# A change to a kernel

A Trainium2 kernel in Tile. Each change is traced through the code before it is run; then its result is given, and at the end why.

## The inputs

From the reference program:

~~~python
D_MODEL = 1024
BATCH = 1
SEQ = 512
DEPTH = 1
CHUNK = 64
D_MIX = D_MODEL
D_RNN = D_MIX // 2
RNN_BLOCKS = 8
RNN_BLOCK = D_RNN // RNN_BLOCKS
CONV_WIDTH = 4
RG_C = 8.0
N_HEADS = 8
HEAD_DIM = 64
D_ATTN = N_HEADS * HEAD_DIM
IDX_HEADS = 8
IDX_DIM = 64
TOPK_KEYS_MAX = 256
Q_BLOCK = 128
N_EXPERTS = 32
TOPK_EXPERTS = 4
D_FF = D_MODEL
SWIGLU_ALPHA = 1.702
SWIGLU_LIMIT = 7.0
MOE_BLOCK = 256
EPS = 1e-6
IN_SPLITS = [D_RNN, D_RNN, D_ATTN, D_ATTN, D_ATTN, IDX_HEADS * IDX_DIM, IDX_DIM, IDX_HEADS]
D_IN = sum(IN_SPLITS)
kernel_name = "hybrid_rglru_dsa_moe_adaln"
_drawn_inputs = setup_inputs
def setup_inputs(seed: int = 0) -> dict:
    key = jax.random.key(seed)
    ks = jax.random.split(key, 26)
    f32 = jnp.float32
    L = DEPTH
    def nrm(k, shape, scale):
        return jax.random.normal(k, shape, f32) * scale
    a_c = jax.random.uniform(ks[12], (L, D_RNN), f32, 0.81, 0.998)
    sig = a_c ** (1.0 / RG_C)
    return {
        "x": nrm(ks[0], (BATCH, SEQ, D_MODEL), 1.0),
        "c": nrm(ks[1], (BATCH, D_MODEL), 1.0),
        "w_ada": nrm(ks[2], (L, D_MODEL, 6 * D_MODEL), 0.5 * D_MODEL ** -0.5),
        "b_ada": nrm(ks[3], (L, 6 * D_MODEL), 0.02),
        "norm1_g": 1.0 + nrm(ks[4], (L, D_MODEL), 0.02),
        "w_in": nrm(ks[5], (L, D_MODEL, D_IN), D_MODEL ** -0.5),
        "conv_w": nrm(ks[6], (L, CONV_WIDTH, D_RNN), CONV_WIDTH ** -0.5),
        "conv_b": nrm(ks[7], (L, D_RNN), 0.02),
        "w_rg_a": nrm(ks[8], (L, RNN_BLOCKS, RNN_BLOCK, RNN_BLOCK), RNN_BLOCK ** -0.5),
        "b_rg_a": nrm(ks[9], (L, D_RNN), 0.02),
        "w_rg_x": nrm(ks[10], (L, RNN_BLOCKS, RNN_BLOCK, RNN_BLOCK), RNN_BLOCK ** -0.5),
        "b_rg_x": nrm(ks[11], (L, D_RNN), 0.02),
        "lru_lambda": jnp.log(sig) - jnp.log1p(-sig),
        "q_norm_g": 1.0 + nrm(ks[13], (L, HEAD_DIM), 0.02),
        "k_norm_g": 1.0 + nrm(ks[14], (L, HEAD_DIM), 0.02),
        "kidx_norm_g": 1.0 + nrm(ks[15], (L, IDX_DIM), 0.02),
        "rg_out_g": 1.0 + nrm(ks[16], (L, D_RNN), 0.02),
        "attn_out_g": 1.0 + nrm(ks[17], (L, D_ATTN), 0.02),
        "w_out": nrm(ks[18], (L, D_MIX, D_MODEL), D_MIX ** -0.5),
        "norm2_g": 1.0 + nrm(ks[19], (L, D_MODEL), 0.02),
        "w_router": nrm(ks[20], (L, D_MODEL, N_EXPERTS), D_MODEL ** -0.5),
        "b_router": nrm(ks[21], (L, N_EXPERTS), 0.01),
        "w1": nrm(ks[22], (L, N_EXPERTS, D_MODEL, 2 * D_FF), D_MODEL ** -0.5),
        "b1": nrm(ks[23], (L, N_EXPERTS, 2 * D_FF), 0.02),
        "w2": nrm(ks[24], (L, N_EXPERTS, D_FF, D_MODEL), D_FF ** -0.5),
        "b2": nrm(ks[25], (L, N_EXPERTS, D_MODEL), 0.02),
    }
def setup_inputs(seed=0):
    import zlib
    import numpy as np
    out = dict(_drawn_inputs(seed))
    spreads = {}
    factors = {'norm1_g': 3.487,
     'conv_b': 3.69,
     'b_rg_a': 8.0,
     'b_rg_x': 8.0,
     'q_norm_g': 8.0,
     'k_norm_g': 8.0,
     'kidx_norm_g': 4.812,
     'rg_out_g': 8.0,
     'attn_out_g': 8.0,
     'norm2_g': 3.954,
     'b_router': 7.618,
     'b1': 8.0,
     'b2': 43.744}
    for name, (base, spread) in spreads.items():
        noise = np.random.default_rng([zlib.crc32(name.encode()), seed]).standard_normal(out[name].shape)
        drawn = base * np.exp(spread * noise) if base else spread * noise
        out[name] = __import__('jax').numpy.asarray(drawn.astype(out[name].dtype))
    for name, factor in factors.items():
        out[name] = (out[name] * factor).astype(out[name].dtype)
    return out
~~~

## The kernel

This version passes the check below. Parts that the changes do not touch are left out, as marked.

~~~python
from contextlib import ExitStack
from functools import partial
import concourse.bass as bass
import concourse.tile as tile
from concourse import mybir
from concourse._compat import with_exitstack
F32 = mybir.dt.float32
F32R = mybir.dt.float32r
BF = mybir.dt.bfloat16
I32 = mybir.dt.int32
AF = mybir.ActivationFunctionType
OP = mybir.AluOpType
AX = mybir.AxisListType
PSUM = bass.MemoryType.PSUM
DRAM = bass.MemoryType.DRAM
S, D, H, HD, E, FF = 512, 1024, 8, 64, 32, 1024
NT = S // 128
KD = D // 128
EPS = 1e-6
NEG = -1.0e30
GONE = -3.0e38
LIMIT = 7.0
GLU_MAX = 6.9999532
CAP = 128
ARENA = 191
SLOT = 16
MAGIC = float(0x5F1FFFF9)
def at(ap, off, dims):
    return bass.AP(tensor=ap.tensor, offset=ap.offset + off, ap=dims)
@with_exitstack
def layer(ctx, tc, x, c, w_ada, b_ada, norm1_g, w_in, conv_w, conv_b, w_rg_a, b_rg_a, w_rg_x, b_rg_x,
# ... lines 32 to 34 left out
    V, A, T, G = nc.vector, nc.scalar, nc.tensor, nc.gpsimd
    dbg = dbg or {}
    def dump(name, t):
        if name in dbg:
            nc.gpsimd.dma_start(dbg[name], t)
    const = ctx.enter_context(tc.tile_pool(name="const", bufs=1))
    dram = ctx.enter_context(tc.tile_pool(name="dram", bufs=1, space=DRAM))
    psp = ctx.enter_context(tc.tile_pool(name="psp", bufs=1, space=PSUM))
    base = (nc.sbuf_usable_end - ARENA * 1024) // 1024 * 1024
    views = {}
    h2_d = dram.tile([S, D], F32, name="h2_d")
    mod_d = dram.tile([4, D], F32, name="mod_d")
    out_rows = out[0]
    bk = [psp.tile([128, 512], F32, name=f"bank{i}") for i in range(8)]
    turn = {}
    def bank(*which):
        n = turn[which] = turn.get(which, -1) + 1
        return bk[which[n % len(which)]]
    def mem(kb, *shape, dt=F32):
        n = 1
        for d in shape:
            n *= d
        key = (kb, n, dt)
        if key not in views:
            assert kb * 1024 % 32 == 0 and kb * 1024 + n * (2 if dt == BF else 4) <= nc.sbuf_usable_end - base
            views[key] = nc.alloc_sbuf_tensor_at(f"mem{len(views)}", [128, n], dt, offset=base + int(kb * 1024)).ap()
        v = views[key]
        if len(shape) > 1:
            names = "abcd"[:len(shape)]
            v = v.rearrange(f"p ({' '.join(names)}) -> p {' '.join(names)}", **dict(zip(names, shape)))
        return v
    def pair(kb, blocks, n, per, src):
        step = per * n / 256
        raw = [mem(kb + step * j, per, n) for j in range(blocks // per)]
        for j, t in enumerate(raw):
            src(t, slice(j * per, j * per + per))
        return raw, [mem(kb + step * j, per, n, dt=F32R) for j in range(blocks // per)]
    R = [SLOT * i for i in range(7)]
# ... lines 73 to 83 left out
    kih, kil = mem(157.75, S, dt=F32R), mem(159.75, S, dt=F32R)
    kds = mem(161.75, S)
    rls = [mem(165.75 + 2 * j, S) for j in range(2)]
    masks = mem(169.75, 1280)
    mask = [masks[:, 64 * i * (i + 1):64 * (i + 1) * (i + 2)] for i in range(NT)]
    kh = mem(141.625, H, S, dt=F32R)
    kl = mem(161.75, 4, S, dt=F32R)
    qT = mem(174.75, H, S, dt=F32R)
    Ps = [mem(121.125 + 2 * j, S) for j in range(4)]
    PTs = [mem(129.125 + 2 * j, 4, 128) for j in range(4)]
    part = mem(R[6], NT, D)
    g1r = mem(157.75, D)
    A2r, sh2r = [mem(140.5 + 4 * j, D) for j in range(2)]
    sqB = mem(137.125, 512)
    jp = mem(187, 128, dt=I32)
    G.iota(jp, pattern=[[1, 128]], base=0, channel_multiplier=-1)
    ident = const.tile([128, 128], F32)
    V.tensor_scalar(ident, jp, 0.0, None, op0=OP.is_equal)
    later = const.tile([128, 128], BF)
    V.tensor_scalar(later, jp, 0.0, None, op0=OP.is_gt)
    onesb = const.tile([128, 128], BF)
    V.memset(onesb, 1.0)
    ones = const.tile([128, 32], F32)
    V.memset(ones, 1.0)
    slots = const.tile([128, 128], BF)
    G.iota(slots, pattern=[[1, 128]], base=0, channel_multiplier=0, allow_small_or_imprecise_dtypes=True)
    tok = const.tile([128, NT], F32)
    G.iota(tok, pattern=[[128, NT]], base=0, channel_multiplier=1, allow_small_or_imprecise_dtypes=True)
    fold = const.tile([128, E], F32)
    V.tensor_add(fold, ident[:, 0:32], ident[:, 32:64])
    V.tensor_add(fold, fold, ident[:, 64:96])
    V.tensor_add(fold, fold, ident[:, 96:128])
    def rstd_of(ss, n, name, t=None):
        if t is None:
            t = const.tile([128, 3, ss.shape[-1]], F32, name=name, tag=name, bufs=2)
        v, y, q = t[:, 0], t[:, 1], t[:, 2]
        V.tensor_scalar(v, ss, 1.0 / n, EPS, op0=OP.mult, op1=OP.add)
        yi = y.bitcast(I32)
        V.tensor_scalar(yi, v.bitcast(I32), 1, None, op0=OP.logical_shift_right)
        V.tensor_scalar(yi, yi, -1.0, MAGIC, op0=OP.mult, op1=OP.add)
        for a, b in ((0.703952253, 0.703952253 * 2.38924456), (0.5, 1.5), (0.5, 1.5)):
            V.scalar_tensor_tensor(q, y, -a, v, op0=OP.mult, op1=OP.mult)
            V.tensor_mul(q, q, y)
            V.scalar_tensor_tensor(y, q, b, y, op0=OP.add, op1=OP.mult)
        return y
    def hilo(hi, lo, src, sub=None):
        A.copy(hi, src)
        (sub or V).tensor_sub(lo, src, hi)
    def mm3(p, ah, al, bh, bl, k, n):
        T.matmul(p, ah, bh, start=(k == 0), stop=False)
        T.matmul(p, al, bh, start=False, stop=False)
        T.matmul(p, ah, bl, start=False, stop=(k == n - 1))
    for i in range(NT):
        nc.sync.dma_start(xn[:, i], x[0, i * 128:(i + 1) * 128, :])
    cc = const.tile([128, KD], F32)
    nc.scalar.dma_start(cc, at(c, 0, [[KD, 128], [1, KD]]))
    wa_v = w_ada[0].rearrange("(p k) n -> p k n", k=KD)
    wi_v = w_in[0].rearrange("(k p) n -> p k n", k=KD)
    ada = [mem(R[3 + j], 4, D) for j in range(4)]
    def load_ada(v, k, n):
        t = ada[2 * (1 - v) + k // 4]
        nc.sync.dma_start(t[:, k % 4:k % 4 + n], wa_v[:, k:k + n, v * D:(v + 1) * D])
    load_ada(1, 0, 4)
    load_ada(1, 4, 4)
# ... lines 148 to 159 left out
    def load_vki(t, ks):
        nc.sync.dma_start(t[:, :, 0:256], wi_v[:, ks, 2304:2560])
        nc.sync.dma_start(t[:, :, 256:328], wi_v[:, ks, 3072:3144])
    def load_in(kb, c0, n=512):
        return pair(kb, KD, n, 2, lambda t, ks: nc.sync.dma_start(t, wi_v[:, ks, c0:c0 + n]))
    def part_of(t, a, b):
        return [v[:, :, a:b] for v in t[0]], [v[:, :, a:b] for v in t[1]]
    ss = const.tile([128, NT], F32)
# ... lines 168 to 183 left out
    svt = const.tile([128, 67], F32)
# ... lines 185 to 188 left out
    cs = const.tile([128, KD], F32)
    A.activation(cs, cc, AF.Tanh, scale=0.5)
    V.scalar_tensor_tensor(cs, cs, 1.0, cc, op0=OP.add, op1=OP.mult)
# ... lines 192 to 203 left out
    A1 = const.tile([128, KD], F32)
    B1 = const.tile([128, KD], F32)
# ... lines 206 to 222 left out
    coef = const.tile([128, 4], F32)
    A.activation(coef, svt[:, 28:32], AF.Exp, scale=-1.0)
    A.activation(coef, coef, AF.Ln, bias=1.0)
    V.tensor_scalar(coef, coef, -4.0, None, op0=OP.mult)
    npiece = [0]
    def split_in(raw, low, sub=None):
        npiece[0] += 1
        hi = mem(whi_at[(npiece[0] + 1) % 2], KD, raw[0].shape[2], dt=F32R)
        for q in range(4):
            hilo(hi[:, 2 * q:2 * q + 2], low[q], raw[q], sub)
        return hi, lambda k: low[k // 2][:, k % 2]
    def tok_piece(t, evac, sub=None):
        n = t[0][0].shape[2]
        hi, lo = split_in(*t, sub)
        for i in range(NT):
            p = bank(0, 1)
            sl = slice(i * 128, (i + 1) * 128)
            for k in range(KD):
                mm3(p[:, :n], hh[:, k, sl], hl[:, k, sl], hi[:, k, :], lo(k), k, KD)
            evac(i, p)
    def ch_piece(t, evac, b0, sub=None):
        hi, lo = split_in(*t, sub)
        for b in range(2):
            p = bank(0, 1)
            sl = slice(b * 128, (b + 1) * 128)
            for k in range(KD):
                mm3(p, hi[:, k, sl], lo(k)[:, sl], hh[:, k, :], hl[:, k, :], k, KD)
            evac(b0 + b, p)
    def halves(piece, t, evac, sub=None):
        for a in range(2):
            piece(part_of(t, 256 * a, 256 * a + 256), *evac(a), sub)
    def ev_vki(i, p):
        A.copy(zv[:, i, 256:512], p[:, 0:256])
        A.copy(kiwi[:, i, :], p[:, 256:328])
    def ev_tok(z, c0):
        return lambda i, p: A.copy(z[:, i, c0:c0 + 256], p[:, :256])
    def ev_qi(b, p):
        a, o = 2 * b, 2 * b + 1
        A.copy(qiT[0:64, a, :], p[0:64])
        V.tensor_sub(qiT[64:128, a, :], p[0:64], qiT[0:64, a, :])
        A.copy(qiT[64:128, o, :], p[64:128])
        V.tensor_sub(qiT[0:64, o, :], p[64:128], qiT[64:128, o, :])
    def ev_xr(b, p):
        A.copy(xrp[:, b, 3:], p)
    def ev_xg(b, p):
        A.copy(gx[:, b, :], p)
    hi, lo = split_in(*w_vki)
    ps = [bk[j] for j in (0, 1, 4, 5)]
# ... lines 271 to 282 left out
    ssk = const.tile([128, NT], F32)
# ... lines 284 to 291 left out
    A.activation(kih, p, AF.Copy, scale=gki)
    V.scalar_tensor_tensor(kil, p, gki, kih, op0=OP.mult, op1=OP.subtract)
    wis = const.tile([128, NT, H], F32)
# ... lines 295 to 312 left out
    m8s = [[const.tile([128, 8], F32, name=f"m8{i}{j}") for j in range(2)] for i in range(1, NT)]
    def select(i, r):
        sc, m8 = mask[i], m8s[i - 1][r % 2]
        V.max(m8, sc)
        V.match_replace(sc, m8, sc, GONE)
        if r == 15:
            V.tensor_scalar(sc, sc, 0.5 * GONE, NEG, op0=OP.is_gt, op1=OP.mult)
# ... lines 320 to 322 left out
    def load_bd():
        G.memset(bd, 0.0)
        for g, w in enumerate((w_rg_a, w_rg_x)):
            for s in range(2):
                nc.sync.dma_start(bd[s * 64:(s + 1) * 64, g, :, s * 64:(s + 1) * 64],
                                    w[0, s::2].rearrange("b i j -> i b j"))
    rg_u, rg_m = mem(174.75, 4, S), mem(182.75, 4, S)
    def rg_in(b):
# ... lines 331 to 337 left out
        A.activation(m, pr, AF.Tanh, scale=0.5, bias=bra(b))
        A.activation(pi, pi, AF.Tanh, scale=0.5, bias=brx(b))
        V.scalar_tensor_tensor(u, pi, 1.0, u, op0=OP.add, op1=OP.mult)
        A.activation(a, m, AF.Exp, scale=coef[:, b:b + 1], bias=coef[:, b:b + 1])
        A.activation(m, m, AF.Tanh, scale=coef[:, b:b + 1], bias=coef[:, b:b + 1])
        A.activation(pr, a, AF.Square)
        V.scalar_tensor_tensor(m, pr, 1.0, m, op0=OP.add, op1=OP.mult)
    def rg_out():
        A.activation(rg_m, rg_m, AF.Sqrt, scale=-0.25)
        A.activation(gx, gx, AF.Gelu_apprx_tanh)
        for b in range(4):
            G.tensor_mul(rg_u[:, b], rg_u[:, b], rg_m[:, b])
            V.tensor_tensor_scan(yR[:, b], xrp[:, b, 3:], rg_u[:, b], 0.0, OP.mult, OP.add)
            G.tensor_mul(yR[:, b], gx[:, b], yR[:, b])
    nld = [0]
    ats = (174.75, 182.75), (R[3], R[3] + 8, 157.75)
    def modulate(st):
        va, vb = ((2, 4), (3, 5))[st]
        brow, rowf, n2row = [mem(R[4] + 2 * j, 512) for j in range(3)]
        for u, v in enumerate((va, vb)):
            nc.sync.dma_start(brow[64 * u:64 * u + 64, :], at(b_ada, v * D, [[512, 2], [0, 32], [1, 512]]))
        if st == 0:
            nc.sync.dma_start(n2row[64:128, :], at(norm2_g, 0, [[512, 2], [0, 32], [1, 512]]))
        p = bank(7)
        for k in range(KD):
            nld[0] += 1
            t = mem(ats[st][nld[0] % len(ats[st])], 2, D)
            nc.sync.dma_start(t, wa_v[:, k].rearrange("p (v n) -> p v n", v=6)[:, va:vb + 1:vb - va])
            for g in range(4):
                T.matmul(p[32 * g:32 * g + 32, :], cs32[:, k, :], t[:, g // 2, 512 * (g % 2):512 * (g % 2) + 512],
                         start=(k == 0), stop=(k == KD - 1))
        V.tensor_add(rowf, p, brow)
        if st == 0:
            V.scalar_tensor_tensor(rowf[64:128, :], rowf[64:128, :], 1.0, n2row[64:128, :], op0=OP.add, op1=OP.mult)
        nc.sync.dma_start(mod_d[2 * st:2 * st + 2, :].rearrange("v (h n) -> (v h) n", h=2), rowf[0:128:32, :])
    for i in range(1, NT):
        scores(i)
# ... lines 375 to 378 left out
    load_bd()
    w_xg = load_in(R[2], 512)
    halves(ch_piece, w_xr, lambda a: (ev_xr, 2 * a), G)
    w_k = load_in(R[0], 1536)
    modulate(1)
    for b in range(4):
        rg_in(b)
    halves(ch_piece, w_xg, lambda a: (ev_xg, 2 * a), G)
    rg_out()
    brt = const.tile([128, E], F32)
    nc.scalar.dma_start(brt, at(b_router, 0, [[0, 128], [1, E]]))
    nc.scalar.dma_start(wrt, w_router[0].rearrange("(p k) e -> p k e", k=KD))
    b1t = const.tile([96, 2 * FF], BF)
    b1f = mem(174.75, 2 * FF)
    for j in range(3):
        nc.scalar.dma_start(b1f[32 * j:32 * j + 32], b1[0])
    b1o = b1f[0:96].rearrange("p (f two) -> p f two", two=2)[:, :, 1]
    G.tensor_scalar(b1o, b1o, 1.0, None, op0=OP.add)
    G.tensor_copy(b1t, b1f[0:96])
    for j in range(1, 3):
        for q in range(j, 3):
            c = slice(32 * q, 32 * q + 32)
            G.tensor_sub(b1f[c], b1f[c], b1t[c])
            G.tensor_copy(b1t[c], b1f[c])
    w_v = load_in(R[1], 2048, 256)
    dump("gx", gx)
    dump("xr", xrp)
    dump("yR", yR)
    def norm_heads(z, name, kb, tmp):
        sa = const.tile([128, NT * H], F32, name="sa" + name)
        for i in range(NT):
            sq = tmp[i % 2].rearrange("p (h d) -> p h d", h=H)
            A.activation(sq, z[:, i].rearrange("p (h d) -> p h d", h=H), AF.Square)
            V.reduce_sum(sa[:, i * H:(i + 1) * H], sq, axis=AX.X)
        return rstd_of(sa, HD, name, mem(kb, 3, NT * H)).rearrange("p (i h) -> p i h", i=NT)
    def prep_k(pr, r):
        k2 = mem(R[4] + 8 + 4 * (pr % 2), NT, 2, 2, HD)
        for i in range(NT):
            z = zk[:, i, pr * 128:(pr + 1) * 128].rearrange("p (h d) -> p h d", h=2)
            V.tensor_mul(k2[:, i], z[:, :, None, :].to_broadcast([128, 2, 2, HD]),
                         r[:, i, 2 * pr:2 * pr + 2, None, None].to_broadcast([128, 2, 2, HD]))
        for s in range(2):
            a = slice(64 * s, 64 * s + 64)
            p = bank(4, 5)
            for i in range(NT):
                T.transpose(p[:, i * 128:(i + 1) * 128], k2[:, i, s].rearrange("p a d -> p (a d)"), ident)
            A.activation(kh[:, 2 * pr + s, :], p, AF.Copy, scale=gk)
            V.scalar_tensor_tensor(kl[a, pr, :], p[a], gk[a], kh[a, 2 * pr + s, :], op0=OP.mult, op1=OP.subtract)
    def prep_q(pr):
        p = bank(4, 5)
        for i in range(NT):
            T.transpose(p[:, i * 128:(i + 1) * 128], zq[:, i, pr * 128:(pr + 1) * 128], ident)
        for s in range(2):
            a, b = slice(64 * s, 64 * s + 64), slice(64 - 64 * s, 128 - 64 * s)
            h = 2 * pr + s
            A.activation(qT[a, h, :], p[a], AF.Copy, scale=gq[a])
            V.scalar_tensor_tensor(qT[b, h, :], p[a], gq[a], qT[a, h, :], op0=OP.mult, op1=OP.subtract)
    def rows_of(t, v):
        nc.sync.dma_start(t, at(mod_d, v * D, [[0, 128], [1, D]]))
    def split_out(a, kb, g):
        raw, low = wo[a]
        hi = mem(kb, 4, D, dt=F32R)
        for b in range(4):
            G.tensor_mul(raw[b][:, 0], raw[b][:, 0], g1r)
            A.activation(hi[:, b], raw[b][:, 0], AF.Copy, scale=g(b))
            V.scalar_tensor_tensor(low[b][:, 0], raw[b][:, 0], g(b), hi[:, b], op0=OP.mult, op1=OP.subtract)
        return hi, [v[:, 0] for v in low]
    ssA = const.tile([128, NT], F32)
    mh, ml = mem(R[3] + 8, 4, S, dt=F32R), mem(R[4], 4, S, dt=F32R)
    def rg_half():
        p = bank(7)
        sq = mem(R[4] + 8, 4, S)
        for b in range(4):
            A.activation(sq[:, b], yR[:, b], AF.Square)
            T.matmul(p[32 * b:32 * b + 32, :], ones, sq[:, b], start=True, stop=True)
        V.tensor_copy(sq[:, 0], p)
        p = bank(7)
        for i in range(NT):
            T.matmul(p[:, i:i + 1], sq[:, 0, i * 128:(i + 1) * 128], fold[:, 0:1], start=True, stop=True)
        V.tensor_copy(ssA, p[:, 0:NT])
        r = rstd_of(ssA, 512, "rs1")
# ... lines 460 to 463 left out
    def rg_out_tile(i, r, wh, wl):
        for n in range(2):
            p = bank(0, 1)
            ns = slice(n * 512, (n + 1) * 512)
            for b in range(4):
                sl = slice(i * 128, (i + 1) * 128)
                mm3(p, mh[:, b, sl], ml[:, b, sl], wh[:, b, ns], wl[b][:, ns], b, 4)
            V.scalar_tensor_tensor(part[:, i, ns], p, r[:, i:i + 1], part[:, i, ns], op0=OP.mult, op1=OP.add)
    halves(tok_piece, w_k, lambda a: (ev_tok(zk, 256 * a),), G)
    rk = norm_heads(zk, "k", 191, rls)
# ... lines 474 to 479 left out
    def load_wo(a):
        wo[a] = pair(R[2 * a], 4, D, 1, lambda t, bs: nc.sync.dma_start(t, wo_v[:, 4 * a + bs.start:4 * a + bs.stop]))
    load_wo(0)
    rows_of(g1r, 0)
    half_a = rg_half()
    halves(tok_piece, w_q, lambda a: (ev_tok(zq, 256 * a),))
    for i in range(NT):
        nc.sync.dma_start(part[:, i], x[0, i * 128:(i + 1) * 128, :])
    load_wo(1)
    rq = norm_heads(zq, "q", 191.5, [mem(174.75 + 2 * j, S) for j in range(2)])
    for i in range(NT):
        z = zq[:, i].rearrange("p (h d) -> p h d", h=H)
        (G if i % 2 else V).tensor_mul(z, z, rq[:, i, :, None].to_broadcast([128, H, HD]))
    for pr in range(4):
        prep_q(pr)
    natt = [0]
    def attend(i):
        n = 128 * (i + 1)
        ts = slice(i * 128, (i + 1) * 128)
        po = bank(6)
        sums = const.tile([128, 2, H], F32, name="sums", tag="sums", bufs=2)
        for h in range(H):
            pr, s = h // 2, h % 2
            a = slice(64 * s, 64 * s + 64)
            p = bank(2, 3)
            T.matmul(p[:, :n], qT[:, h, ts], kh[:, h, :n], start=True, stop=False)
            T.matmul(p[:, :n], qT[a, h, ts], kl[a, pr, :n], start=False, stop=True)
            natt[0] += 1
            P, PT = Ps[natt[0] % 4], PTs[natt[0] % 4]
            low = const.tile([128, 1], F32, name="low", tag="low", bufs=4)
            V.tensor_tensor_reduce(P[:, :n], p[:, :n], mask[i], -float(HD ** -0.5), 3.0e38, OP.add, OP.min, low)
            A.activation(P[:, :n], P[:, :n], AF.Exp, scale=-1.0, bias=low, accum_out=sums[:, 0, h:h + 1])
            pp = bank(4, 5)
            for j in range(i + 1):
                T.transpose(pp[:, j * 128:(j + 1) * 128], P[:, j * 128:(j + 1) * 128], ident)
            (A.copy if h % 2 else V.tensor_copy)(PT[:, 0:i + 1, :], pp[:, :n].rearrange("p (j q) -> p j q", j=i + 1))
            for j in range(i + 1):
                T.matmul(po[:, h * HD:(h + 1) * HD], PT[:, j, :], zv[:, j, h * HD:(h + 1) * HD],
                         start=(j == 0), stop=(j == i))
        V.reciprocal(sums[:, 1], sums[:, 0])
        V.tensor_mul(yB[:, i].rearrange("p (h d) -> p h d", h=H), po.rearrange("p (h d) -> p h d", h=H),
                     sums[:, 1, :, None].to_broadcast([128, H, HD]))
    selb = const.tile([128, NT, E], BF)
    gts = const.tile([128, NT, E], F32)
    c0 = const.tile([128, E], F32)
    def router_weights():
        cols = const.tile([128, 2, KD], F32, name="cols2")
        for j in range(2):
            nc.sync.dma_start(cols[:, j, :], at(mod_d, (1 + j) * D, [[KD, 128], [1, KD]]))
        p = bank(7)
        for k in range(KD):
            T.matmul(p[:, :E], cols[:, 1, k:k + 1].to_broadcast([128, 128]), wrt[:, k, :], start=(k == 0), stop=(k == KD - 1))
        V.tensor_add(c0, p[:, :E], brt)
        V.tensor_mul(wrt, wrt, cols[:, 0, :, None].to_broadcast([128, KD, E]))
    def mix_tile(i, wh, wl):
        y = yB[:, i]
        ssB = const.tile([128, 1], F32, name="ssB", tag="ssB", bufs=2)
        A.activation(sqB, y, AF.Square, accum_out=ssB)
# ... lines 538 to 540 left out
        for b in range(4):
            T.transpose(p[:, b], y[:, b * 128:(b + 1) * 128], ident)
        hilo(bh, bl, p)
        o = part[:, i]
        for n in range(2):
            p = bank(0, 1)
            ns = slice(n * 512, (n + 1) * 512)
            for b in range(4):
                mm3(p, bh[:, b], bl[:, b], wh[:, b, ns], wl[b][:, ns], b, 4)
            V.scalar_tensor_tensor(o[:, ns], p, r, o[:, ns], op0=OP.mult, op1=OP.add)
    def router_tile(i):
        o = part[:, i]
        x2T = mem(112 + 4 * (i % 2), KD, 128)
        h2 = mem(172 + 4 * (i % 2), D)
        for q in range(2):
            p = bank(4, 5)
            for k in range(4):
                T.transpose(p[:, k * 128:(k + 1) * 128], o[:, 4 * q + k::KD], ident)
            A.copy(x2T[:, 4 * q:4 * q + 4, :], p.rearrange("p (k t) -> p k t", k=4))
        ss2 = const.tile([128, 1], F32, name="ss2", tag="ss2", bufs=2)
        A.activation(h2, o, AF.Square, accum_out=ss2)
        p = bank(7)
        for k in range(KD):
            T.matmul(p[:, :E], x2T[:, k, :], wrt[:, k, :], start=(k == 0), stop=(k == KD - 1))
        r = rstd_of(ss2, D, "r2")
        lg = const.tile([128, E], F32, name="lgr", tag="lgr", bufs=2)
        V.scalar_tensor_tensor(lg, p[:, :E], r, c0, op0=OP.mult, op1=OP.add)
        if "logits" in dbg:
            nc.gpsimd.dma_start(dbg["logits"][i * 128:(i + 1) * 128, :], lg)
        m8 = const.tile([128, 12], F32, name="m8r", tag="m8r", bufs=2)
        V.max(m8[:, 0:8], lg)
        V.tensor_scalar(m8[:, 8:12], m8[:, 0:4], -1.0, None, op0=OP.mult)
        V.memset(m8[:, 4:8], 3.0e38)
        mr = const.tile([128, E], F32, name="mr", tag="mr", bufs=2)
        V.match_replace(mr, m8[:, 0:8], lg, GONE)
        V.tensor_scalar(selb[:, i, :], mr, 0.5 * GONE, None, op0=OP.is_lt)
        st = const.tile([128, 6], F32, name="str", tag="str", bufs=2)
        A.activation(st[:, 2:6], m8[:, 0:4], AF.Exp, bias=m8[:, 8:9], accum_out=st[:, 0:1])
        A.activation(lg, lg, AF.Exp, bias=m8[:, 8:9])
        for q in range(2):
            ns = slice(q * 512, (q + 1) * 512)
            V.scalar_tensor_tensor(h2[:, ns], o[:, ns], r, A2r[:, ns], op0=OP.mult, op1=OP.mult)
            (V if q else G).tensor_add(h2[:, ns], h2[:, ns], sh2r[:, ns])
        nc.sync.dma_start(h2_d[i * 128:(i + 1) * 128, :], h2)
        V.reciprocal(st[:, 1:2], st[:, 0:1])
        V.scalar_tensor_tensor(gts[:, i, :], lg, st[:, 1:2], selb[:, i, :], op0=OP.mult, op1=OP.mult)
    for r in range(16):
        for i in (2, 3):
            select(i, r)
    upto_me = mem(191.5, 128, dt=BF)
    V.tensor_sub(upto_me, onesb, later)
    for i in (3, 2, 1, 0):
        attend(i)
    router_weights()
    for i in range(NT):
        rg_out_tile(i, *half_a)
    for t, v in ((A2r, 1), (sh2r, 2)):
        rows_of(t, v)
    half_b = split_out(1, R[5], gat)
# ... lines 600 to 605 left out
    BT = 32
    BLOCKS = [3, 3] + [4] * 6 + [3] * 10 + [2] * 12 + [1] * 2
    ranks = {n: [r for r in range(2, E) if BLOCKS[r] == n] for n in (1, 2, 3, 4)}
    ORDER = [0, 1] + [ranks[n].pop(0) for n in [4, 2, 3, 2, 3] * 5 + [4, 2, 1, 2, 1]]
    NBS = [BLOCKS[r] for r in ORDER]
    xgs = [mem(144, D), mem(112, D), mem(116, D)]
    xTs = [mem(124 + 4 * j, KD, CAP) for j in range(2)]
    aT = mem(132, 4, 2, 128)
    biasb = [mem(136 + 2 * j, 512) for j in range(2)]
    act = mem(140, 4, 256)
    ys = [mem(120 + 2 * j, 512) for j in range(2)]
    g2h = mem(187, 512)
    b2f = mem(183, D)
    ysum = mem(189, 512)[0:64]
    gT = mem(189, S)
    nslot = [0]
    slots_at = (R[0], R[1], R[3], R[2], R[5], R[4], R[6], 148, 164)
    out_half = out_rows.rearrange("s (m n) -> (s m) n", m=2)
    idx_all = const.tile([128, E], I32)
    idx_h = const.tile([128, 2, E], I32)
    gate_h = const.tile([128, 2, E], F32)
    spread = mem(180, 256).rearrange("p (r b m t) -> p r b m t", r=2, b=2, m=2)
    mvec = const.tile([128, 1], F32)
    foldb = const.tile([128, 2], BF)
    rpos = const.tile([128, E], F32)
    tgs = [const.tile([128, 2, 8], F32, name=f"rtg{j}") for j in range(2)]
    sels = const.tile([128, NT, E], BF)
    gtss = const.tile([128, NT, E], F32)
    perm = const.tile([128, E], F32)
    permb = const.tile([128, E], BF)
    ids = const.tile([128, E], I32)
    cnt = const.tile([128, E], F32)
    pos = const.tile([128, NT, E], F32)
    pay = const.tile([128, NT, E, 5], BF)
    gone = const.tile([128, E], F32)
    for m in range(2):
        G.tensor_copy(spread[:, :, :, m, :], ident.rearrange("p (r b t) -> p r b t", r=2, b=2))
    for j in range(4):
        G.memset(mvec[32 * j:32 * j + 32], float(j % 2))
    G.tensor_copy(foldb, fold[:, 0:2])
    for t in tgs:
        G.memset(t, 0.0)
    for i in range(NT):
        G.memset(pay[:, i, :, 0], float(i))
        G.tensor_copy(pay[:, i, :, 1], tok[:, 0:1].to_broadcast([128, E]))
    for j in range(E):
        G.memset(rpos[:, j:j + 1], float(ORDER[j]))
        G.memset(gone[:, j:j + 1], float(BT * NBS[j]))
    for j in range(2):
        nc.scalar.dma_start(g2h[64 * j:64 * j + 64, :], at(mod_d, 3 * D, [[512, 2], [0, 32], [1, 512]]))
    def places(sel, gate, c0, c1):
        n = c1 - c0
        pp, pn = bank(2, 3), bank(2, 3)
        for i in range(NT):
            c = slice(i * E, i * E + n)
            for j in range(i):
                T.matmul(pp[:, c], onesb, sel[:, j, c0:c1], start=(j == 0), stop=False)
            T.matmul(pp[:, c], later, sel[:, i, c0:c1], start=(i == 0), stop=True)
            T.matmul(pn[:, c], upto_me, sel[:, i, c0:c1], start=True, stop=(i == NT - 1))
            for j in range(i + 1, NT):
                T.matmul(pn[:, c], onesb, sel[:, j, c0:c1], start=False, stop=(j == NT - 1))
        un, df, rem = [mem(150 + 0.5 * j, NT, E)[:, :, 0:n] for j in range(3)]
        V.tensor_add(un, pn[:, :NT * E].rearrange("p (i e) -> p i e", i=NT)[:, :, 0:n], tok[:, :, None].to_broadcast([128, NT, n]))
        V.tensor_sub(df, pp[:, :NT * E].rearrange("p (i e) -> p i e", i=NT)[:, :, 0:n], un)
        V.tensor_mul(df, df, sel[:, :, c0:c1])
        V.tensor_add(pos[:, :, c0:c1], df, un)
        g = gate[:, :, c0:c1]
        V.tensor_copy(pay[:, :, c0:c1, 2], g)
        V.tensor_sub(rem, g, pay[:, :, c0:c1, 2])
        V.tensor_copy(pay[:, :, c0:c1, 3], rem)
        V.tensor_sub(rem, rem, pay[:, :, c0:c1, 3])
        V.tensor_copy(pay[:, :, c0:c1, 4], rem)
    def rank_experts():
        p = bank(2, 3)
        for i in range(NT):
            T.transpose(p[0:E, i * 128:(i + 1) * 128], gts[:, i, :], ident)
        A.copy(gT[0:E], p[0:E])
        pc = bank(2, 3)
        for j in range(NT):
            T.matmul(pc[:, 0:E], onesb, selb[:, j, :], start=(j == 0), stop=(j == NT - 1))
        key = mem(151.5, 3, E)
        mine = mem(152, 8)
        V.tensor_scalar(key[:, 1], slots[:, 0:E], -1.0, float(E - 1), op0=OP.mult, op1=OP.add)
        V.tensor_scalar(key[:, 2, 0:2], key[:, 1, 0:2], float(E * 1024), None, op0=OP.mult)
        V.tensor_add(key[:, 1, 0:2], key[:, 1, 0:2], key[:, 2, 0:2])
        V.scalar_tensor_tensor(key[:, 0], pc[:, 0:E], float(E), key[:, 1], op0=OP.mult, op1=OP.add)
        V.tensor_mul(key[:, 2], key[:, 0], fold)
        V.reduce_sum(mine[:, 1:2], key[:, 2], axis=AX.X)
        V.tensor_scalar(key[:, 2], key[:, 0], mine[:, 1:2], None, op0=OP.is_gt)
        V.reduce_sum(mine[:, 2:3], key[:, 2], axis=AX.X)
        V.tensor_scalar(perm, rpos, mine[:, 2:3], None, op0=OP.is_equal)
        G.tensor_copy(permb, perm)
        p = bank(2, 3)
        for i in range(NT):
            T.matmul(p[:, i * E:(i + 1) * E], gT[0:E, i * 128:(i + 1) * 128], perm[0:E], start=True, stop=True)
        T.matmul(p[:, NT * E:NT * E + E], tok[0:E, 0:1].to_broadcast([E, 128]), perm[0:E], start=True, stop=True)
        V.tensor_copy(gtss, p[:, :NT * E].rearrange("p (i e) -> p i e", i=NT))
        V.tensor_copy(ids, p[:, NT * E:NT * E + E])
        V.tensor_scalar(sels, gtss, 0.0, None, op0=OP.is_gt)
        pc = bank(2, 3)
        for j in range(NT):
            T.matmul(pc[:, :E], onesb, sels[:, j, :], start=(j == 0), stop=(j == NT - 1))
        V.tensor_copy(cnt, pc[:, :E])
    def wslot(blocks, n, src):
        nslot[0] += 1
        kb = slots_at[(nslot[0] - 1) % len(slots_at)]
        t = [mem(kb + 8 * j, blocks, n) for j in range(2)]
        for j in range(2):
            nc.sync.dma_start(t[j], src(j))
        return t
    nroute = [0]
    def route(e0, n, place=None, load=None):
        place = place or (lambda i, e: pos[:, i, e:e + 1])
        load = load or (lambda i, e: pay[:, i, e, :])
        p = bank(4, 5)
        for e in range(e0, e0 + n):
            oh = mem(181 + e % 2, NT, CAP, dt=BF)
            for i in range(NT):
                V.tensor_scalar(oh[:, i, :], slots, place(i, e), None, op0=OP.is_equal)
            for i in range(NT):
                T.matmul(p[:, (e - e0) * 8:(e - e0) * 8 + 5], oh[:, i, :], load(i, e),
                         start=(i == 0), stop=(i == NT - 1))
        v = const.tile([128, 8, 5], F32, name="rtv", tag="rtv", bufs=2)
        nroute[0] += 1
        tg = tgs[nroute[0] % 2]
        V.tensor_copy(v[:, :n], p[:, :8 * n].rearrange("p (n c) -> p n c", c=8)[:, :, 0:5])
        V.scalar_tensor_tensor(tg[:, 0, :n], v[:, :n, 0], 128.0, v[:, :n, 1], op0=OP.mult, op1=OP.add)
        V.tensor_copy(idx_all[:, e0:e0 + n], tg[:, 0, :n])
        V.tensor_add(v[:, :n, 2], v[:, :n, 2], v[:, :n, 3])
        V.tensor_add(tg[:, 1, :n], v[:, :n, 2], v[:, :n, 4])
        p = bank(4, 5)
        for r in range(2):
            T.matmul(p[:, 16 * r:16 * r + 16], spread[:, r].rearrange("p b m t -> p (b m t)"),
                     tg.rearrange("p c e -> p (c e)"), start=True, stop=True)
        u = p[:, 0:32].rearrange("p (r c e) -> p r c e", r=2, c=2)
        V.tensor_scalar(idx_h[:, :, e0:e0 + n], u[:, :, 0, :n], 2.0, mvec, op0=OP.mult, op1=OP.add)
        V.tensor_copy(gate_h[:, :, e0:e0 + n], u[:, :, 1, :n])
    def gather(r, to, nb):
        a = slice(0, BT * nb)
        G.indirect_dma_start(out=xgs[to][a], out_offset=None, in_=h2_d,
                             in_offset=bass.IndirectOffsetOnAxis(ap=idx_all[a, r:r + 1], axis=0))
    def turn_x(j, frm, nb):
        n = BT * (4 if nb == 3 else nb)
        for q in range(2):
            p = bank(4, 5).rearrange("p (k t) -> p k t", k=4)
            for k in range(4):
                T.transpose(p[:, k, 0:n], xgs[frm][0:n, 4 * q + k::KD], ident[0:n, 0:n])
            (V.tensor_copy if q else A.copy)(xTs[j % 2][:, 4 * q:4 * q + 4, 0:n], p[:, :, 0:n])
    def bias(j, col):
        p = bank(4, 5)
        for n in range(4):
            T.matmul(p[32 * n:32 * n + 32, :], col[0:96].to_broadcast([96, 32]), b1t[:, n * 512:(n + 1) * 512], start=True, stop=True)
        A.copy(biasb[j % 2], p)
    def load_up(src):
        return [t for q in range(4) for t in wslot(1, 2 * FF, lambda j: src[:, 2 * q + j:2 * q + j + 1, :])]
    def load_down(src):
        return [t for q in range(2) for t in wslot(2, D, lambda j: src[:, 2 * q + j])]
    def up(j, w, nb):
        xT = xTs[j % 2]
        for k in range(KD):
            for b in range(nb):
                for n in range(4):
                    T.matmul(bk[b][32 * n:32 * n + 32, :], xT[:, k, BT * b:BT * b + BT], w[k][:, 0, n * 512:(n + 1) * 512],
                             start=(k == 0), stop=(k == KD - 1))
    def glu(j, nb):
        for b in range(nb):
            V.tensor_add(bk[b], bk[b], biasb[j % 2])
            u = bk[b].rearrange("p (f two) -> p f two", two=2)
            A.activation(act[:, b], u[:, :, 0], AF.Gelu_apprx_sigmoid)
            V.tensor_scalar(u[:, :, 1], u[:, :, 1], LIMIT + 1.0, 1.0 - LIMIT, op0=OP.min, op1=OP.max)
            V.scalar_tensor_tensor(act[:, b], act[:, b], GLU_MAX, u[:, :, 1], op0=OP.min, op1=OP.mult)
    def turn_act(nb):
        for r in range((nb + 1) // 2):
            p = bank(4, 5).rearrange("p (b c t) -> p b c t", b=2, c=2)
            m = min(2, nb - 2 * r)
            for b in range(m):
                for c in range(2):
                    T.transpose(p[:, b, c], act[:, 2 * r + b, c::2], ident)
            (V.tensor_copy if r else A.copy)(aT[:, 2 * r:2 * r + m], p[:, 0:m])
    def down(w, nb):
        for n in range(4):
            for c in range(2):
                for b in range(nb // 2 * 2):
                    for m in range(2):
                        o = 64 * (b % 2) + 32 * m
                        T.matmul(bk[6 + b // 2][o:o + 32, :], aT[:, b, c, BT * n:BT * n + BT],
                                 w[n][:, c, m * 512:(m + 1) * 512], start=(n + c == 0), stop=(n == 3 and c == 1))
            if nb % 2:
                for c in range(2):
                    for m in range(2):
                        o = 64 * c + 32 * m
                        T.matmul(bk[6 + nb // 2][o:o + 32, :], aT[:, nb - 1, c, BT * n:BT * n + BT],
                                 w[n][:, c, m * 512:(m + 1) * 512], start=(n == 0), stop=(n == 3))
    def add_out(j, nb):
        for h in range((nb + 1) // 2):
            a = slice(0, 64 * min(2, nb - 2 * h))
            if nb - 2 * h == 1:
                A.copy(ysum, bk[6 + h][64:128])
                V.tensor_add(ysum, bk[6 + h][a], ysum)
            V.scalar_tensor_tensor(ys[h][a], ysum if nb - 2 * h == 1 else bk[6 + h][a], gate_h[a, h, j:j + 1], g2h[a],
                                   op0=OP.mult, op1=OP.mult)
            G.indirect_dma_start(out=out_half, out_offset=bass.IndirectOffsetOnAxis(ap=idx_h[a, h, j:j + 1], axis=0),
                                 in_=ys[h][a], in_offset=None, compute_op=OP.add)
    def gated_bias():
        nc.scalar.dma_start(b2f[0:E], b2[0])
        g2r = mem(140, D)[0:E]
        nc.scalar.dma_start(g2r, at(mod_d, 3 * D, [[0, E], [1, D]]))
        V.tensor_mul(b2f[0:E], b2f[0:E], g2r)
        for i in range(NT):
            for n in range(2):
                p = bank(2, 3)
                ns = slice(n * 512, (n + 1) * 512)
                T.matmul(p, gT[0:E, i * 128:(i + 1) * 128], b2f[0:E, ns], start=True, stop=True)
                V.tensor_add(part[:, i, ns], part[:, i, ns], p)
            nc.scalar.dma_start(out_rows[i * 128:(i + 1) * 128, :], part[:, i])
    w1_of = lambda e: w1[0, e].rearrange("e (p k) n -> p (e k) n", k=KD)
    w2_of = lambda e: w2[0, e].rearrange("e (n p c) d -> p (e n) c d", n=4, c=2)
    whose = {}
    def expert(j):
        if j < 2:
            return slice(j, j + 1)
        if j not in whose:
            whose[j] = nc.values_load(ids[0:1, j:j + 1], engines=[mybir.EngineType.SP], min_val=0, max_val=E - 1)
        return bass.ds(whose[j], 1)
    bias_col = lambda j: foldb[:, j:j + 1] if j < 2 else permb[:, j:j + 1]
    xg_of = lambda j: 2 - j if j < 2 else (j - 2) % 3
    places(selb, gts, 0, 2)
    route(0, 2)
    gather(0, xg_of(0), NBS[0])
    gather(1, xg_of(1), NBS[1])
    turn_x(0, xg_of(0), NBS[0])
    bias(0, bias_col(0))
    rank_experts()
    places(sels, gtss, 2, E)
    route(2, 2)
    gated_bias()
    for j in range(E + 1):
        nb = NBS[j] if j < E else 0
        if j + 2 < E:
            gather(j + 2, xg_of(j + 2), NBS[j + 2])
        if j < E:
            w = load_up(w1_of(expert(j)))
            up(j, w, nb)
            glu(j, nb)
        if j + 1 < E:
            turn_x(j + 1, xg_of(j + 1), NBS[j + 1])
            bias(j + 1, bias_col(j + 1))
        if j:
            down(load_down(w2_of(expert(j - 1))), NBS[j - 1])
            add_out(j - 1, NBS[j - 1])
        if j < E:
            turn_act(nb)
        if j % 4 == 0 and j + 4 < E:
            route(j + 4, 4)
    nb = const.tile([128, E], F32)
    upto = const.tile([128, E], F32)
    wk = mem(112, E)
    ones_e = mem(112.25, E)
    over = mem(112.75, E)
    V.memset(ones_e, 1.0)
    V.tensor_sub(over, cnt, gone)
    V.tensor_scalar(nb, over, 0.0, None, op0=OP.is_gt)
    for j in range(1, S // CAP):
        V.tensor_scalar(wk, over, float(j * CAP), None, op0=OP.is_gt)
        V.tensor_add(nb, nb, wk)
    V.tensor_tensor_scan(upto, ones_e, nb, 0.0, OP.mult, OP.add)
    more = const.tile([128, 1], I32)
    V.tensor_copy(more, upto[:, E - 1:E])
    now = const.tile([128, 1], F32)
    V.memset(now, 0.0)
    selb1 = const.tile([128, 1], BF)
    blocks = nc.values_load(more[0:1, 0:1], min_val=0, max_val=E * S // CAP)
    with tc.For_i(0, blocks, 1):
        col = const.tile([128, 6], F32)
        ei = const.tile([128, 1], I32)
        hot = mem(112.5, E)
        V.tensor_scalar(wk, upto, now, None, op0=OP.is_le)
# ... lines 883 to 888 left out
        V.reduce_sum(col[:, 1:2], wk, axis=AX.X)
        V.scalar_tensor_tensor(col[:, 2:3], col[:, 2:3], float(CAP), col[:, 1:2], op0=OP.mult, op1=OP.add)
        V.tensor_scalar(col[:, 5:6], col[:, 2:3], float(S - CAP), None, op0=OP.min)
        V.tensor_scalar(now, now, 1.0, None, op0=OP.add)
        V.tensor_mul(wk, hot, ids)
        V.reduce_sum(col[:, 3:4], wk, axis=AX.X)
        V.tensor_copy(ei, col[:, 3:4])
        V.tensor_mul(wk, hot, perm)
        V.reduce_sum(col[:, 3:4], wk, axis=AX.X)
        V.tensor_copy(selb1, col[:, 3:4])
        posE = mem(113, NT)
        todo = mem(113.25, NT)
        payE = mem(113.5, NT, 5, dt=BF)
        for i in range(NT):
            V.tensor_mul(wk, hot, pos[:, i, :])
# ... lines 904 to 923 left out
_INS = ['x', 'c', 'w_ada', 'b_ada', 'norm1_g', 'w_in', 'conv_w', 'conv_b', 'w_rg_a', 'b_rg_a', 'w_rg_x', 'b_rg_x',
        'lru_lambda', 'q_norm_g', 'k_norm_g', 'kidx_norm_g', 'rg_out_g', 'attn_out_g', 'w_out', 'norm2_g',
        'w_router', 'b_router', 'w1', 'b1', 'w2', 'b2']
def kernel(**inputs):
# ... lines 928 to 932 left out
    for name in _INS:
        a = np.ascontiguousarray(inputs[name])
        arrays[f"in_{name}_dram"] = a
        args.append(nc.dram_tensor(f"in_{name}_dram", a.shape, mybir.dt.from_np(a.dtype), kind="ExternalInput").ap())
    args.append(nc.dram_tensor("out_0_dram", (1, S, D), F32, kind="ExternalOutput").ap())
# ... lines 938 to 942 left out
~~~

## The check

Each version is built for the chip and then run in the instruction-level simulator with its race detector on. The run must end, and the outputs must be finite and agree with the reference within bounds. A version can fail by a data race, a semaphore race, a deadlock, NaN or inf, wrong values, a read of memory that it has not written, or a refusal by the build. The simulator fills memory that was never written with NaN and refuses most reads of bytes that still belong to an earlier tile. Tile gives a tile its slot at its first write; tiles of one tag take their slots in the order in which the code first writes them, while other ready work may be reordered; a deadlock over slots is found when the kernel is built. The race detector takes semaphore waits and drains, with what follows from them, as order. Queue order serves between TensorE's matmuls and transposes, except in the row-tile case below; on another engine it does not order a compute instruction's write after an earlier compute instruction's read, whatever the distance. It also counts as data races, when nothing orders them, two engines on one PSUM bank and 32-partition quadrant, reads included; two matmuls from different row tiles of one tiling mode into one bank and quadrant; and two Pool instructions in which different Q7 cores both read or both write the same 16 partitions, the cores being counted from each operand's start partition. A wait on an engine's compute instruction covers its earlier compute instructions. Most reads of SBUF or PSUM bytes last written under another tensor's name are refused, padding included.

## Change 1, to the kernel above

~~~diff
--- before.py
+++ after.py
@@ -93,7 +93,7 @@
     PTs = [mem(129.125 + 2 * j, 4, 128) for j in range(4)]
     part = mem(R[6], NT, D)
     g1r = mem(157.75, D)
-    A2r, sh2r = [mem(140.5 + 4 * j, D) for j in range(2)]
+    A2r, sh2r = mem(140.5, D), mem(120, D)
     sqB = mem(137.125, 512)
     jp = mem(187, 128, dt=I32)
     G.iota(jp, pattern=[[1, 128]], base=0, channel_multiplier=-1)
@@ -388,18 +388,6 @@
     brt = const.tile([128, E], F32)
     nc.scalar.dma_start(brt, at(b_router, 0, [[0, 128], [1, E]]))
     nc.scalar.dma_start(wrt, w_router[0].rearrange("(p k) e -> p k e", k=KD))
-    b1t = const.tile([96, 2 * FF], BF)
-    b1f = mem(174.75, 2 * FF)
-    for j in range(3):
-        nc.scalar.dma_start(b1f[32 * j:32 * j + 32], b1[0])
-    b1o = b1f[0:96].rearrange("p (f two) -> p f two", two=2)[:, :, 1]
-    G.tensor_scalar(b1o, b1o, 1.0, None, op0=OP.add)
-    G.tensor_copy(b1t, b1f[0:96])
-    for j in range(1, 3):
-        for q in range(j, 3):
-            c = slice(32 * q, 32 * q + 32)
-            G.tensor_sub(b1f[c], b1f[c], b1t[c])
-            G.tensor_copy(b1t[c], b1f[c])
     w_v = load_in(R[1], 2048, 256)
     dump("gx", gx)
     dump("xr", xrp)
@@ -492,6 +480,18 @@
         (G if i % 2 else V).tensor_mul(z, z, rq[:, i, :, None].to_broadcast([128, H, HD]))
     for pr in range(4):
         prep_q(pr)
+    b1t = const.tile([96, 2 * FF], BF)
+    b1f = mem(R[3], 2 * FF)
+    for j in range(3):
+        nc.sync.dma_start(b1f[32 * j:32 * j + 32], b1[0])
+    b1o = b1f[0:96].rearrange("p (f two) -> p f two", two=2)[:, :, 1]
+    G.tensor_scalar(b1o, b1o, 1.0, None, op0=OP.add)
+    G.tensor_copy(b1t, b1f[0:96])
+    for j in range(1, 3):
+        for q in range(j, 3):
+            c = slice(32 * q, 32 * q + 32)
+            G.tensor_sub(b1f[c], b1f[c], b1t[c])
+            G.tensor_copy(b1t[c], b1f[c])
     natt = [0]
     def attend(i):
         n = 128 * (i + 1)
@@ -551,7 +551,7 @@
     def router_tile(i):
         o = part[:, i]
         x2T = mem(112 + 4 * (i % 2), KD, 128)
-        h2 = mem(172 + 4 * (i % 2), D)
+        h2 = mem(124 + 4 * (i % 2), D)
         for q in range(2):
             p = bank(4, 5)
             for k in range(4):
@@ -581,7 +581,7 @@
             ns = slice(q * 512, (q + 1) * 512)
             V.scalar_tensor_tensor(h2[:, ns], o[:, ns], r, A2r[:, ns], op0=OP.mult, op1=OP.mult)
             (V if q else G).tensor_add(h2[:, ns], h2[:, ns], sh2r[:, ns])
-        nc.sync.dma_start(h2_d[i * 128:(i + 1) * 128, :], h2)
+        nc.gpsimd.dma_start(h2_d[i * 128:(i + 1) * 128, :], h2)
         V.reciprocal(st[:, 1:2], st[:, 0:1])
         V.scalar_tensor_tensor(gts[:, i, :], lg, st[:, 1:2], selb[:, i, :], op0=OP.mult, op1=OP.mult)
     for r in range(16):
@@ -617,9 +617,9 @@
     g2h = mem(187, 512)
     b2f = mem(183, D)
     ysum = mem(189, 512)[0:64]
-    gT = mem(189, S)
+    gT = mem(189, 128)
     nslot = [0]
-    slots_at = (R[0], R[1], R[3], R[2], R[5], R[4], R[6], 148, 164)
+    slots_at = (164, 148, R[0], R[1], R[3], R[2], R[5], R[4], R[6])
     out_half = out_rows.rearrange("s (m n) -> (s m) n", m=2)
     idx_all = const.tile([128, E], I32)
     idx_h = const.tile([128, 2, E], I32)
@@ -652,7 +652,9 @@
         G.memset(rpos[:, j:j + 1], float(ORDER[j]))
         G.memset(gone[:, j:j + 1], float(BT * NBS[j]))
     for j in range(2):
-        nc.scalar.dma_start(g2h[64 * j:64 * j + 64, :], at(mod_d, 3 * D, [[512, 2], [0, 32], [1, 512]]))
+        nc.sync.dma_start(g2h[64 * j:64 * j + 64, :], at(mod_d, 3 * D, [[512, 2], [0, 32], [1, 512]]))
+    for i in range(NT):
+        nc.sync.dma_start(b2f[32 * i:32 * i + 32], b2[0])
     def places(sel, gate, c0, c1):
         n = c1 - c0
         pp, pn = bank(2, 3), bank(2, 3)
@@ -664,7 +666,7 @@
             T.matmul(pn[:, c], upto_me, sel[:, i, c0:c1], start=True, stop=(i == NT - 1))
             for j in range(i + 1, NT):
                 T.matmul(pn[:, c], onesb, sel[:, j, c0:c1], start=False, stop=(j == NT - 1))
-        un, df, rem = [mem(150 + 0.5 * j, NT, E)[:, :, 0:n] for j in range(3)]
+        un, df, rem = [mem(132 + 0.5 * j, NT, E)[:, :, 0:n] for j in range(3)]
         V.tensor_add(un, pn[:, :NT * E].rearrange("p (i e) -> p i e", i=NT)[:, :, 0:n], tok[:, :, None].to_broadcast([128, NT, n]))
         V.tensor_sub(df, pp[:, :NT * E].rearrange("p (i e) -> p i e", i=NT)[:, :, 0:n], un)
         V.tensor_mul(df, df, sel[:, :, c0:c1])
@@ -678,13 +680,13 @@
     def rank_experts():
         p = bank(2, 3)
         for i in range(NT):
-            T.transpose(p[0:E, i * 128:(i + 1) * 128], gts[:, i, :], ident)
-        A.copy(gT[0:E], p[0:E])
+            T.matmul(p[32 * i:32 * i + 32, 0:128], gts[:, i, :], ident, start=True, stop=True)
+        A.copy(gT, p[:, 0:128])
         pc = bank(2, 3)
         for j in range(NT):
             T.matmul(pc[:, 0:E], onesb, selb[:, j, :], start=(j == 0), stop=(j == NT - 1))
-        key = mem(151.5, 3, E)
-        mine = mem(152, 8)
+        key = mem(133.5, 3, E)
+        mine = mem(134, 8)
         V.tensor_scalar(key[:, 1], slots[:, 0:E], -1.0, float(E - 1), op0=OP.mult, op1=OP.add)
         V.tensor_scalar(key[:, 2, 0:2], key[:, 1, 0:2], float(E * 1024), None, op0=OP.mult)
         V.tensor_add(key[:, 1, 0:2], key[:, 1, 0:2], key[:, 2, 0:2])
@@ -697,7 +699,7 @@
         G.tensor_copy(permb, perm)
         p = bank(2, 3)
         for i in range(NT):
-            T.matmul(p[:, i * E:(i + 1) * E], gT[0:E, i * 128:(i + 1) * 128], perm[0:E], start=True, stop=True)
+            T.matmul(p[:, i * E:(i + 1) * E], gT[32 * i:32 * i + 32], perm[32 * i:32 * i + 32], start=True, stop=True)
         T.matmul(p[:, NT * E:NT * E + E], tok[0:E, 0:1].to_broadcast([E, 128]), perm[0:E], start=True, stop=True)
         V.tensor_copy(gtss, p[:, :NT * E].rearrange("p (i e) -> p i e", i=NT))
         V.tensor_copy(ids, p[:, NT * E:NT * E + E])
@@ -807,16 +809,16 @@
             G.indirect_dma_start(out=out_half, out_offset=bass.IndirectOffsetOnAxis(ap=idx_h[a, h, j:j + 1], axis=0),
                                  in_=ys[h][a], in_offset=None, compute_op=OP.add)
     def gated_bias():
-        nc.scalar.dma_start(b2f[0:E], b2[0])
-        g2r = mem(140, D)[0:E]
-        nc.scalar.dma_start(g2r, at(mod_d, 3 * D, [[0, E], [1, D]]))
-        V.tensor_mul(b2f[0:E], b2f[0:E], g2r)
-        for i in range(NT):
-            for n in range(2):
-                p = bank(2, 3)
-                ns = slice(n * 512, (n + 1) * 512)
-                T.matmul(p, gT[0:E, i * 128:(i + 1) * 128], b2f[0:E, ns], start=True, stop=True)
+        g2r = mem(120, D)
+        nc.sync.dma_start(g2r, at(mod_d, 3 * D, [[0, 128], [1, D]]))
+        V.tensor_mul(b2f, b2f, g2r)
+        for n in range(2):
+            ns = slice(n * 512, (n + 1) * 512)
+            for i in range(NT):
+                p = bank(3, 6, 7)
+                T.matmul(p, gT[32 * i:32 * i + 32], b2f[32 * i:32 * i + 32, ns], start=True, stop=True)
                 V.tensor_add(part[:, i, ns], part[:, i, ns], p)
+        for i in range(NT):
             nc.scalar.dma_start(out_rows[i * 128:(i + 1) * 128, :], part[:, i])
     w1_of = lambda e: w1[0, e].rearrange("e (p k) n -> p (e k) n", k=KD)
     w2_of = lambda e: w2[0, e].rearrange("e (n p c) d -> p (e n) c d", n=4, c=2)
@@ -838,7 +840,6 @@
     rank_experts()
     places(sels, gtss, 2, E)
     route(2, 2)
-    gated_bias()
     for j in range(E + 1):
         nb = NBS[j] if j < E else 0
         if j + 2 < E:
@@ -850,6 +851,8 @@
         if j + 1 < E:
             turn_x(j + 1, xg_of(j + 1), NBS[j + 1])
             bias(j + 1, bias_col(j + 1))
+        if j == 0:
+            gated_bias()
         if j:
             down(load_down(w2_of(expert(j - 1))), NBS[j - 1])
             add_out(j - 1, NBS[j - 1])
~~~

### Trace

1. The hunks in the diff's order.
- `sh2r` moves from 144.5 to 120 KiB (120–124); `A2r` stays at 140.5.
- The `b1t` build leaves its place after `rg_out()` and reappears after `prep_q`, with `b1f` at `R[3]` (48–56 KiB), loaded on the sync queue.
- `h2` moves from 172/176 to 124/128 KiB; its store to `h2_d` goes to the GpSimd queue.
- `gT` shrinks from [128, 512] to [128, 128] at 189 KiB.
- `slots_at` starts at 164, 148, then 0, 16, 48, 32, 80, 64, 96.
- `g2h` loads on the sync queue; `b2f` (183–187) gets `b2[0]` four times, on partitions 32i.
- `un, df, rem` move to 132–133.5; `key` to 133.5, `mine` to 134.
- `rank_experts` writes four [32, 128] blocks with matmuls into partitions 32i of one bank of (2, 3).
- The `gtss` matmuls read `gT` and `perm` at partitions 32i.
- `gated_bias` uses all 128 partitions, `g2r` at 120, banks (3, 6, 7), stores after the adds, and runs inside trip j = 0.

2. The new transposition. `T.matmul(p[32 * i:32 * i + 32, 0:128], gts[:, i, :], ident, start=True, stop=True)`: the stationary operand is [128, 32], the moving one [128, 128], both fp32 in SBUF and both starting at partition 0. The output is [32, 128] at partitions 0, 32, 64, 96. These are four column tiles in one row tile. The Trainium skill's "PSUM — Partial Sum Buffer" states that different column tiles may use one bank together, and that `first_mm` clears bits only in the quadrants written. Each matmul owns one quadrant. `A.copy(gT, p[:, 0:128])` reads 128 partitions × 128 columns, all four blocks written. After it, partition 32i + e of `gT` holds expert e's gates for token tile i.

3. Is `perm` valid on partitions 32–127? `fold[p, e]` is 1 where p mod 32 = e. `key[:, 0]` comes from `pc`, a product with `onesb`, so every partition holds the same row. `mine[:, 1:2]` is the key of expert p mod 32, and `V.tensor_scalar(perm, rpos, mine[:, 2:3], ...)` writes all 128 partitions. So `perm[32 * i:32 * i + 32]` equals `perm[0:E]`, and the product gives the intended permuted gates.

4. The `gtss` matmuls, by hand. One `p = bank(2, 3)` is taken before the loop and serves all trips. The stationary operand `gT[32 * i:32 * i + 32]` is [32, 128], the moving one [32, 32], the output [128, 32].
- i = 0: operands at partition 0, row tile 0, columns 0–31, partitions 0–127.
- i = 1: operands at partition 32, row tile 32, columns 32–63, same bank, all four quadrants.
- i = 2: row tile 64, columns 64–95.
- i = 3: row tile 96, columns 96–127.
- The `tok[0:E, 0:1]` matmul: row tile 0 again, columns 128–159.

The Trainium skill's "TensorE: Matmul & The Clock Gate" states that the row position of a tile is the start partition of its operands, and that K = 32 matmuls in distinct row groups run concurrently. All five have K = 32 and 128 output partitions, hence one tiling mode. Before the change every one sat at partition 0, a single row tile, where queue order sufficed.

5. Does anything order these five against each other? They are consecutive TensorE instructions. Their inputs are `gT` (ScalarE copy), `perm` (VectorE) and `tok`; the waits for `gT` and `perm` are met before trip 0, and a wait on another engine does not tell trip 1 that trip 0 has finished. The output columns are disjoint, and no write-after-write wait joins them. Tile gives two TensorE instructions on one bank queue order only, and the check says that queue order does not serve across row tiles. The first instructions of another engine on this bank, `V.tensor_copy(gtss, ...)` and `V.tensor_copy(ids, ...)`, come after all five. The Trainium skill's "PSUM — Partial Sum Buffer" states that two writes from different row tiles of one mode into one bank and quadrant collide, and that software must order them. Trips 0 and 1 are such a pair in every quadrant, and the check counts it as a data race.

6. `gated_bias` also uses row tiles; is it the same fault? The eight matmuls take banks 3, 6, 7, 3, 6, 7, 3, 6 with row tiles 0, 32, 64, 96, 0, 32, 64, 96. Neighbours are on different banks. Bank 3 is written by the first (row 0) and the fourth (row 96), but `V.tensor_add(part[:, i, ns], part[:, i, ns], p)` reads the first result, and the fourth must wait for that read, which waited for the first matmul. That chain orders every reuse. `NBS[0]` = 3, so `up(0)` holds banks 0–2 and bank 3 is free; banks 6 and 7 are first taken by `down` in trip 1.

7. Placement before attention. `b1f` covers 48–56 KiB and `mh` starts at `R[3] + 8` = 56, so the two touch without overlap. Its three DMAs write partitions 0–95 under its own name before `b1o` is read. Whether `zq`, `zk`, `zv`, `yR` or `yB` lives at 48–56 is fixed in lines left out and is not judged here. The Pool instructions of the block start all operands at the same partition: `b1f[c]` and `b1t[c]` share `c`. `b1t` is first read in `bias`, long after.

8. Placement after attention. `sh2r` (120–124) and `h2` (124–132) overlay `Ps` (121.125–129.125) and `PTs` (129.125–137.125). `rows_of(sh2r, 2)` follows the last `attend` in the code, and `h2` is written in full by `A.activation(h2, o, AF.Square, ...)` before any read. `x2T` ends at 120. The calls of `router_tile` and the places of `bh`, `bl` in `mix_tile` are left out. `xTs` at 124–132 is written by `turn_x` after the gathers, which read `h2_d` and so follow the stores out of `h2`.

9. Scratch at 132–134 lies under `aT` (132–136). `places(sels, gtss, 2, E)` and `rank_experts` end before `turn_act` first writes `aT`, and each scratch view is written before it is read. `g2r = mem(120, D)` shares its view with `sh2r`, is reloaded, and is consumed before `add_out(0)` writes `ys` in trip 1.

10. Weight slots. `load_up` of trip 0 takes four 16 KiB slots: 164, 148, 0, 16. Slot 164 ends at 180, where `spread` begins; slot 148 begins where `xgs[0]` ends. `load_up` of trip 1 takes 48, 32, 80, 64, `load_down` takes 96 and 164. `part` sits at 96–112, and its stores stand at the end of `gated_bias` in trip 0, ahead of that load in the code. The stores to `out_rows` also precede the first scatter-add, in trip 1. `gT` (189–189.5) is last read in `gated_bias`, before `ysum` is written in `add_out(0)`. `b2f` overlays the tail of `qT`, unused after `attend`.

11. Weighing. The printed moves close at steps 6 to 10, with some placements resting on lines left out. The fault of steps 4 and 5 does not depend on schedule or data: `rank_experts` always runs, and it issues matmuls from row tiles 0, 32, 64 and 96 into one bank with only queue order between them. The operands are legal, so the build should succeed. The race detector is expected to stop at the `gtss` matmuls with a PSUM bank conflict.

Verdict before the run: it fails with a data race (chance of passing: 7 in 100).

### Result

The version failed with a data race.

~~~text
PsumBankConflict: PSUM bank conflict (core 0): PE WRITE(bank2_67) and the earlier PE WRITE(bank2_67) both use PSUM bank 2, partitions 0-31, and nothing orders them: the earlier instruction is PE instruction #1686 and engine PE is only synchronized with PE instructions through #1685. PSUM collision: two Tensor Engine matmuls from different row tiles (stationary operands at SBUF partitions 0 and 32, tiling mode 32x128) write the same PSUM bank quadrant (partitions 0-127 and 0-127) without ordering. The PE array runs different row tiles of one tiling mode concurrently; on trn2 this is NRT error 1004 (PSUM_COLLISION) at 4 or more fp32 columns per matmul and silently wrong sums at 1-2 columns.
Prior Instruction I-3148 :  PE Matmult wait:S[Activation_49]>=283 out=[dt.float32@bank2_67_set:[[512, 128], [1, 32]]] in=[dt.float32@perm_2952_set:[[32, 32], [1, 32]], dt.float32@mem129_2940_set:[[128, 32], [1, 128]]] start_tensor_calc=True stop_tensor_calc=True tile_size=(32, 128) tile_position=(0, 0) 
Current Instruction I-3149 :  PE Matmult out=[dt.float32@bank2_67_set+32:[[512, 128], [1, 32]]] in=[dt.float32@perm_2952_set+1024:[[32, 32], [1, 32]], dt.float32@mem129_2940_set+4096:[[128, 32], [1, 128]]] start_tensor_calc=True stop_tensor_calc=True tile_size=(32, 128) tile_position=(32, 0) 
~~~

## Trying a fix

Steps 4 and 5 found this. I-3148 is trip i = 0 of the `gtss` loop, tile_position (0, 0); I-3149 is trip 1, at (32, 0). Both write bank2_67. A repair must put an evacuation between row tiles sharing a bank, as `gated_bias` does.

~~~diff
--- before.py
+++ after.py
@@ -698,10 +698,11 @@
         V.tensor_scalar(perm, rpos, mine[:, 2:3], None, op0=OP.is_equal)
         G.tensor_copy(permb, perm)
+        for i in range(NT):
+            p = bank(2, 3)
+            T.matmul(p[:, 0:E], gT[32 * i:32 * i + 32], perm[32 * i:32 * i + 32], start=True, stop=True)
+            V.tensor_copy(gtss[:, i, :], p[:, 0:E])
         p = bank(2, 3)
-        for i in range(NT):
-            T.matmul(p[:, i * E:(i + 1) * E], gT[32 * i:32 * i + 32], perm[32 * i:32 * i + 32], start=True, stop=True)
-        T.matmul(p[:, NT * E:NT * E + E], tok[0:E, 0:1].to_broadcast([E, 128]), perm[0:E], start=True, stop=True)
-        V.tensor_copy(gtss, p[:, :NT * E].rearrange("p (i e) -> p i e", i=NT))
-        V.tensor_copy(ids, p[:, NT * E:NT * E + E])
+        T.matmul(p[:, 0:E], tok[0:E, 0:1].to_broadcast([E, 128]), perm[0:E], start=True, stop=True)
+        V.tensor_copy(ids, p[:, 0:E])
         V.tensor_scalar(sels, gtss, 0.0, None, op0=OP.is_gt)
         pc = bank(2, 3)
~~~

Neighbouring row tiles now use different banks. Each reuse waits for a VectorE copy that waited for the earlier matmul, so the bank conflict closes. Five `bank(2, 3)` turns replace one, which keeps the later parity, and no SBUF is added. `gated_bias` already has such a chain. The remaining risk is a fault hidden behind this one, likely in the moved placements of `b1f`, `h2` or the weight slots, where left-out lines matter. Chance of passing: 82 in 100.

The patched version passed the check.

The pass confirms that the loop over two banks closes the conflict at `gtss` and that no second fault shows in the check; the patched version was not run on a chip. It cures the fault. Trips two apart can no longer overlap. "A repair must put an evacuation between row tiles sharing a bank" is too strong: giving each row tile its own bank would also do. The remark on moved placements was a guess at left-out lines, and the pass shows no fault there.

## Why change 1 failed

The deciding rule, in the message and in the Trainium skill's "PSUM — Partial Sum Buffer": row tiles of one tiling mode run concurrently and must be ordered when they share a bank and quadrant. The earlier kernel read `gT[0:E, ...]` and `perm[0:E]`, one row tile, where queue order serves.

With 32 fp32 columns per matmul, the skill page and the message both give error 1004 on a chip (not run).

The trace in hindsight. Steps 4 and 5 decided it, and their conclusion holds. One clause of step 7 is false: `b1t` is not first read in `bias`, since `G.tensor_sub(b1f[c], b1f[c], b1t[c])` already reads it in the block that builds it; the verdict does not rest on that clause. The failing run fixes the bank that step 4 left open as bank 2 and confirms that the build accepts the operands. Steps 7 and 8 rested on left-out lines for what lives at 48–56 KiB and for the calls of `router_tile`; the patched version keeps those placements, and the bank rotation of step 6, so the check accepts them. No second fault was named.

To carry over. When a change moves the operands of K = 32 matmuls to partition slices `32 * i`, list each matmul's row tile, bank and quadrants. Two matmuls from different row tiles of one tiling mode that would share a bank and quadrant need separate banks or quadrants, or a semaphore chain such as an evacuating read between them, or an explicit drain, since disjoint columns and queue order do not protect them.
